# A change to a kernel

A Trainium2 kernel in Tile for eight cores. Each change is traced through the code before it is run; then its result is given, and at the end why.

## The inputs

From the reference program:

~~~python
D_MODEL = 1024
BATCH = 1
SEQ = 256
DEPTH = 2
N_MIXERS = 2
N_HEADS = 16
HEAD_DIM = D_MODEL // N_HEADS
MOBA_BLOCK = 256
MOBA_TOPK = 3
Q_CHUNK = 32
ROPE_THETA = 10000.0
CONV_WIDTH = 3
D_FF = 2816
RMS_EPS = 1e-6
NEG_INF = -1e30
N_CONV_LAYERS = (DEPTH + 1) // 2
N_ATTN_LAYERS = DEPTH // 2
kernel_name = "hybrid_shortconv_moba_convffn"
_drawn_inputs = setup_float32
def setup_float32(seed: int = 0) -> dict:
    key = jax.random.key(0)
    ks = jax.random.split(key, 16)
    D = D_MODEL
    f32 = jnp.float32
    def nrm(k, shape, scale):
        return jax.random.normal(k, shape, dtype=f32) * scale
    return {
        "x": nrm(ks[0], (BATCH, SEQ, D), 1.0),
        "mix_norm": 1.0 + nrm(ks[1], (DEPTH, D), 0.02),
        "sc_w_in": nrm(ks[2], (N_CONV_LAYERS, D, 3 * D), D ** -0.5),
        "sc_w_conv": nrm(ks[3], (N_CONV_LAYERS, CONV_WIDTH, D), CONV_WIDTH ** -0.5),
        "sc_w_out": nrm(ks[4], (N_CONV_LAYERS, D, D), D ** -0.5),
        "moba_w_qkv": nrm(ks[5], (N_ATTN_LAYERS, D, 3 * D), D ** -0.5),
        "moba_w_o": nrm(ks[6], (N_ATTN_LAYERS, D, D), D ** -0.5),
        "ffn_norm": 1.0 + nrm(ks[7], (DEPTH, D), 0.02),
        "ffn_w_up": nrm(ks[8], (DEPTH, D, 2 * D_FF), D ** -0.5),
        "ffn_w_conv": nrm(ks[9], (DEPTH, CONV_WIDTH, 2 * D_FF), CONV_WIDTH ** -0.5),
        "ffn_w_down": nrm(ks[10], (DEPTH, D_FF, D), D_FF ** -0.5),
        "final_norm": 1.0 + nrm(ks[11], (D,), 0.02),
    }
def setup_float32(seed=0):
    import zlib
    import numpy as np
    out = dict(_drawn_inputs(seed))
    spreads = {}
    factors = {'ffn_norm': 3.469, 'final_norm': 2.827}
    for name, (base, spread) in spreads.items():
        noise = np.random.default_rng([zlib.crc32(name.encode()), seed]).standard_normal(out[name].shape)
        drawn = base * np.exp(spread * noise) if base else spread * noise
        out[name] = __import__('jax').numpy.asarray(drawn.astype(out[name].dtype))
    for name, factor in factors.items():
        out[name] = (out[name] * factor).astype(out[name].dtype)
    return out
def setup_inputs():
    return {k: jnp.asarray(v).astype(jnp.bfloat16) for k, v in setup_float32(0).items()}
~~~

## The kernel

This version passes the check below.

~~~python
from contextlib import ExitStack
import numpy as np
import ml_dtypes
import concourse.bass as bass
from concourse import mybir
BF = mybir.dt.bfloat16
F32 = mybir.dt.float32
ACT = mybir.ActivationFunctionType
ALU = mybir.AluOpType
AX = mybir.AxisListType
ENG = mybir.EngineType
D = 1024
S = 256
T = 128
FF = 2816
FO = FF // 8
EPS = 1e-6
ALL8 = ("core_a", "core_b", "hbm")
KT = (128, 128, 96)
def input_shard_spec():
    return {
        "sc_w_out": (None, None, ALL8),
        "sc_w_conv": (None, None, ALL8),
        "ffn_norm": (None, ALL8),
        "moba_w_o": (None, None, ALL8),
        "ffn_w_down": (None, ALL8, None),
    }
def _consts():
    p = np.arange(128)
    mask = np.where(p[None, :] <= p[:, None], 0.0, -1e30).astype(np.float32)
    perm = np.zeros((128, 128), np.float32)
    for i in range(128):
        if (i % 64) < 32:
            perm[i + 32, i] = -1.0
        else:
            perm[i - 32, i] = 1.0
    blk = (p[:, None] % 16 == p[None, :] % 16).astype(np.float32)
    inv = (np.float32(10000.0) ** (-np.arange(32, dtype=np.float32) / np.float32(32))).astype(np.float32)
    ang = np.arange(S, dtype=np.float32)[:, None] * inv[None, :]
    cos = np.cos(ang).astype(np.float32).T[p % 32]
    sin = np.sin(ang).astype(np.float32).T[p % 32]
    return np.concatenate([mask, perm, blk, cos, sin], axis=1).astype(ml_dtypes.bfloat16)
def kernel(tc, ins, outs):
    nc = tc.nc
    pe, ve, sc, gp, sp = nc.tensor, nc.vector, nc.scalar, nc.gpsimd, nc.sync
    out = outs[0]
    cb_d = nc.inline_tensor(_consts(), name="cb_const")
    pid = nc.partition_id()
    with ExitStack() as es:
        wp = es.enter_context(tc.sbuf_pool(name="wp", bufs=1))
        ap = es.enter_context(tc.sbuf_pool(name="ap", bufs=2))
        psP = es.enter_context(tc.psum_pool(name="psP", bufs=5))
        psM = es.enter_context(tc.psum_pool(name="psM", bufs=2))
        psW = es.enter_context(tc.psum_pool(name="psW", bufs=1))
        def W(shape, dt, name):
            return wp.tile(shape, dt, name=name)
        def PS(shape, dt=F32):
            return psP.tile(shape, dt, name="psP")
        def PM(shape, dt=F32):
            return psM.tile(shape, dt, name="psM")
        idt = W([128, 128], BF, "idt")
        ident = idt[:]
        cb = W([128, 896], BF, "cb")
        maskb, perm, cf = cb[:, 0:128], cb[:, 128:256], cb[:, 384:896]
        warm_w = W([128, 512], BF, "warm_w")
        blkf = W([128, 128], F32, "blkf")
        x_sb = W([128, 2, D], BF, "x_sb")
        w_in = [W([128, 8, 128], BF, f"w_in{b}") for b in range(3)]
        w_out = W([128, 8, 128], BF, "w_out")
        w_qkv = [W([128, 8, 128], BF, f"w_qkv{b}") for b in range(3)]
        w_o = W([128, 8, 128], BF, "w_o")
        w_up = [[[W([128, 4, FO], BF, f"w_up{l}{g}{k}") for k in range(2)] for g in range(2)] for l in range(2)]
        w_dn = [[W([128, D], BF, f"w_dn{l}{i}") for i in range(3)] for l in range(2)]
        st0 = W([8, 128], BF, "st0")
        stg = W([3, 128], BF, "stg")
        stc3 = W([3, 128], BF, "stc3")
        stc = W([12, FO], BF, "stc")
        g0T = W([128, 8], F32, "g0T")
        wT = W([128, 6], F32, "wT")
        wC = W([128, 3, 12], F32, "wC")
        gfin = W([128, 128], BF, "gfin")
        dg_sc = W([128, 3, 128], BF, "dg_sc")
        dg = [W([128, 3, 6, 128], BF, f"dg{l}") for l in range(2)]
        onesf = W([128, 128], F32, "onesf")
        onesb = W([128, 128], BF, "onesb")
        expo = W([128, 1], F32, "expo")
        cvb = W([128, 2 + S], BF, "cvb")
        hb = [[W([128, 2, 2 + S], BF, f"hb{l}_{i}") for i in range(3)] for l in range(2)]
        kT = W([128, S], BF, "kT")
        vsb = [W([128, 128], BF, f"vsb{h}") for h in range(2)]
        def G2(shape, dt, name):
            return [W(shape, dt, f"{name}_{h}") for h in range(2)]
        y_s, ev_y = G2([128, T], BF, "y_s"), G2([128, 8, T], BF, "ev_y")
        xg_s = [G2([128, T], BF, f"xg_s{i}") for i in range(3)]
        ev_x = [G2([128, 8, T], BF, f"ev_x{i}") for i in range(3)]
        ss_s = [G2([1, T], F32, f"ss_s{i}") for i in range(3)]
        ev_ss = [G2([8, T], F32, f"ev_ss{i}") for i in range(3)]
        xhi = [G2([128, T], BF, f"xhi{i}") for i in range(3)]
        xlo = [G2([128, T], BF, f"xlo{i}") for i in range(2)]
        ev_x3 = G2([128, 8, 16], BF, "ev_x3")
        p0_s, ev_p0 = G2([128, 8, T], BF, "p0_s"), G2([128, 8, T], BF, "ev_p0")
        o_s, ev_o = G2([128, T], BF, "o_s"), G2([128, 8, T], BF, "ev_o")
        p1_s, ev_p1 = G2([128, D], BF, "p1_s"), G2([128, 8, 128], BF, "ev_p1")
        f_s, ev_f = G2([128, 128], BF, "f_s"), G2([128, D], BF, "ev_f")
        def dep(inst, on):
            tc.add_manual_dep(
                inst.ins, on.ins.name,
                mybir.DependencyInfo(mybir.DependencyClass.Sync, mybir.DependencyReason.DATA), reason="load window",
            )
        def colw(name, l, off, n):
            return ins[name][l, :, bass.ds(pid * n + off, n)].rearrange("(r p) n -> p r n", p=128)
        def first_loads():
            sc.dma_start(out=x_sb[:, 0, :], in_=ins["x"][0, 0:128, :])
            sc.dma_start(out=x_sb[:, 1, :], in_=ins["x"][0, 128:256, :])
            sc.dma_start(out=st0[:], in_=ins["mix_norm"][0, :].rearrange("(r p) -> r p", p=128))
            sc.preload_act_table_set("exp_and_others")
            sp.dma_start(out=w_in[2][:], in_=colw("sc_w_in", 0, 2 * D, 128))
            sp.dma_start(out=stg[2:3, :], in_=ins["mix_norm"][1:2, bass.ds(pid * 128, 128)])
            sp.dma_start(
                out=stc[:],
                in_=ins["ffn_w_conv"].rearrange("l j (g c) -> (l j) g c", g=2)[:, :, bass.ds(pid * FO, FO)],
            )
            for b in (1, 0):
                sp.dma_start(out=w_in[b][:], in_=colw("sc_w_in", 0, b * D, 128))
            sp.dma_start(out=stg[0:2, :], in_=ins["ffn_norm"][:, :])
            sp.dma_start(out=w_out[:], in_=ins["sc_w_out"][0, :, :].rearrange("(p r) n -> p r n", p=128))
        def load_up_piece(l, j, gate):
            g, k = j // 2, j % 2
            d = sp.dma_start(
                out=w_up[l][g][k][:],
                in_=ins["ffn_w_up"][l, 512 * k : 512 * k + 512, bass.ds(pid * FO + g * FF, FO)].rearrange(
                    "(r p) n -> p r n", p=128
                ),
            )
            if gate is not None:
                dep(d, gate)
        def load_dn(l, gate):
            for i in range(3):
                d = sp.dma_start(
                    out=w_dn[l][i][0 : KT[i], :], in_=ins["ffn_w_down"][l, 128 * i : 128 * i + KT[i], :]
                )
                if gate is not None:
                    dep(d, gate)
        def load_qkv(b, gate):
            dep(sp.dma_start(out=w_qkv[b][:], in_=colw("moba_w_qkv", 0, b * D, 128)), gate)
        def load_consts(gate):
            dep(sp.dma_start(out=cb[:], in_=cb_d[:, :]), gate)
        def load_wo(gate):
            dep(sp.dma_start(out=w_o[:], in_=ins["moba_w_o"][0, :, :].rearrange("(p r) n -> p r n", p=128)), gate)
        def load_gfin(gate):
            d = sp.dma_start(
                out=gfin[:],
                in_=ins["final_norm"].rearrange("(q d) -> q d", q=8).unsqueeze(1).broadcast_to([8, 16, 128]),
            )
            dep(d, gate)
        groups = [list(range(8))]
        shared = [t for lst in (ev_y, *ev_x, *ev_ss, ev_x3, ev_p0, ev_o, ev_p1, ev_f) for t in lst]
        cc = es.enter_context(
            tc.collective(replica_groups=groups, shared_outs=[t[:] for t in shared], sems=24)
        )
        slot = iter(range(24))
        def send(dst, src, **kw):
            sem = cc.sems[next(slot)]
            inc = cc.remote_dma_broadcast_einops(dst[:], src, remote_sem=sem, **kw)
            cc.wait_inc(sem, inc, acquire=[dst[:]])
        AG = "R p f -> S p R f"
        AGP = dict(repeat="R (a r) f -> S (R a) r f", sizes={"a": 16, "r": 8})
        ve.memset(warm_w[:], 0.0)
        ve.memset(onesf[:], 1.0)
        ve.memset(onesb[:], 1.0)
        ve.memset(expo[:], -0.5)
        ve.memset(cvb[:, 0:2], 0.0)
        for l in range(2):
            for i in range(3):
                ve.memset(hb[l][i][:, :, 0:2], 0.0)
        def rsq(src, dst, scale=1.0 / D):
            v = ap.tile([128, 1], F32, name="vtmp")
            ve.tensor_scalar(v[:], src, scale, EPS, ALU.mult, ALU.add)
            gp.tensor_tensor(dst, v[:], expo[:], ALU.pow)
        def diag_of(dst, src, pat, m=128):
            gp.affine_select(
                out=dst, in_=src, pattern=pat, compare_op=ALU.is_equal, fill=0.0, base=0, channel_multiplier=-1
            )
        pw = psW.tile([128, 512], F32, name="psW")
        def warm(n):
            for _ in range(n):
                pe.matmul(pw[:], warm_w[:, 0:128], warm_w[:], start=True, stop=True)
        def setup_g0():
            ps = PM([128, 8], BF)
            pe.transpose(ps[:], st0[:], idt[0:8, 0:8])
            ve.tensor_copy(g0T[:], ps[:])
        def setup_gains():
            ps = PM([128, 3], BF)
            pe.transpose(ps[:], stg[:], idt[0:3, 0:3])
            ve.tensor_copy(wT[:, 3:6], ps[:])
        def setup_wc():
            ps = PM([128, 3], BF)
            pe.transpose(ps[:], stc3[:], idt[0:3, 0:3])
            ve.tensor_copy(wT[:, 0:3], ps[:])
        def setup_dgsc():
            diag_of(dg_sc[:], wT[:, 0:3].unsqueeze(2).broadcast_to([128, 3, 128]), [[0, 3], [1, 128]])
        def setup_conv():
            ps = PM([128, 3, 12], BF)
            for i in range(3):
                n = KT[i]
                pe.transpose(ps[0:n, i, :], stc[:, 128 * i : 128 * i + n], idt[0:12, 0:12])
            ve.tensor_copy(wC[:, 0:2, :], ps[:, 0:2, :])
            ve.tensor_copy(wC[0:96, 2, :], ps[0:96, 2, :])
        def setup_diag(l, i):
            n = KT[i]
            diag_of(
                dg[l][0:n, i, :, :], wC[0:n, i, 6 * l : 6 * l + 6].unsqueeze(2).broadcast_to([n, 6, 128]),
                [[0, 6], [1, 128]],
            )
        class Mix:
            def __init__(self, h):
                self.h = h
                self.p = {}
            def sq(self):
                sq = ap.tile([128, D], BF, name="sq")
                self.ss = ap.tile([128, 1], F32, name="ss")
                sc.activation(sq[:], x_sb[:, self.h, :], ACT.Square, accum_out=self.ss[:])
            def pow(self):
                r = ap.tile([128, 1], F32, name="r0")
                rsq(self.ss[:], r[:])
                self.dr = ap.tile([128, 128], BF, name="diagr")
                diag_of(self.dr[:], r[:].broadcast_to([128, 128]), [[1, 128]])
            def rr(self):
                pb = PM([128, 128])
                pe.matmul(pb[:], onesb[:], self.dr[:], start=True, stop=True)
                self.rb = ap.tile([128, 128], F32, name="rb0")
                self.rb2 = ap.tile([128, 128], F32, name="rb2")
                sc.activation(self.rb2[:], pb[:], ACT.Square)
                sc.copy(self.rb[:], pb[:])
            def tr_(self, q):
                if q == 0:
                    self.hT = ap.tile([128, 8, 128], BF, name="hT")
                    self.pt = []
                ps = PS([128, 4, 128], BF)
                for k in range(4):
                    kk = 4 * q + k
                    pe.transpose(ps[:, k, :], x_sb[:, self.h, 128 * kk : 128 * kk + 128], ident)
                self.pt.append(ps)
            def ev(self, q):
                gb = g0T[:, 4 * q : 4 * q + 4].unsqueeze(2).broadcast_to([128, 4, 128])
                ve.tensor_tensor(self.hT[:, 4 * q : 4 * q + 4, :], self.pt[q][:], gb, ALU.mult)
            def mm(self, b):
                self.p[b] = ps = PS([128, 128])
                for k in range(8):
                    pe.matmul(ps[:], w_in[b][:, k, :], self.hT[:, k, :], start=(k == 0), stop=(k == 7))
            def cv(self):
                vv = ap.tile([128, 128], F32, name="vv")
                ve.tensor_tensor(vv[:], self.p[2][:], self.rb2[:], ALU.mult)
                c0 = 2 + T * self.h
                ve.tensor_tensor(cvb[:, c0 : c0 + T], self.p[1][:], vv[:], ALU.mult)
            def conv(self):
                h = self.h
                self.pc = PS([128, 128])
                for j in range(3):
                    pe.matmul(
                        self.pc[:], dg_sc[:, j, :], cvb[:, T * h + j : T * h + j + T], start=(j == 0), stop=(j == 2)
                    )
                self.cr = ap.tile([128, 128], F32, name="cr")
                ve.tensor_tensor(self.cr[:], self.pc[:], self.rb[:], ALU.mult)
            def y(self):
                h = self.h
                i = ve.tensor_tensor(y_s[h][:], self.p[0][:], self.cr[:], ALU.mult)
                send(ev_y[h], y_s[h][:], **AGP)
                return i
        GAIN = (3, 5, 4)
        def emit_x(i, h, ps):
            g = wT[:, GAIN[i] : GAIN[i] + 1]
            inst = ve.tensor_scalar(xg_s[i][h][:], ps[:], g, 0.0, ALU.mult, ALU.add)
            send(ev_x[i][h], xg_s[i][h][:], repeat=AG)
            sq = ap.tile([128, T], BF, name="sqx")
            sc.activation(sq[:], ps[:], ACT.Square)
            return inst, sq, ps
        def ss_x(i, h, st):
            _, sq, ps = st
            pr = PM([1, T])
            pe.matmul(pr[:], onesb[:, 0:1], sq[:], start=True, stop=True)
            inst = sc.copy(ss_s[i][h][:], pr[:])
            send(ev_ss[i][h], ss_s[i][h][:], repeat="R p f -> S (R p) f")
            sc.copy(xhi[i][h][:], ps[:])
            if i < 2:
                ve.tensor_tensor(xlo[i][h][:], ps[:], xhi[i][h][:], ALU.subtract)
            return inst
        def add_res(ps, i, h):
            pe.matmul(ps[:], ident, xhi[i][h][:], start=True, stop=False)
            pe.matmul(ps[:], ident, xlo[i][h][:], start=False, stop=False)
        def r_col(i, h):
            pc = PM([128, 1])
            pe.matmul(pc[:], ev_ss[i][h][:], onesf[0:8, 0:1], start=True, stop=True)
            r = ap.tile([128, 1], F32, name="rcol")
            rsq(pc[:], r[:])
            dr = ap.tile([128, 128], BF, name="diagr")
            diag_of(dr[:], r[:].broadcast_to([128, 128]), [[1, 128]])
            return r, dr
        def r_row(dr):
            pb = PM([128, 128])
            pe.matmul(pb[:], onesb[:], dr[:], start=True, stop=True)
            rb = ap.tile([128, 128], F32, name="rbc")
            sc.copy(rb[:], pb[:])
            return rb
        def s2(h):
            ps = PS([128, T])
            pe.matmul(ps[:], x_sb[:, h, bass.ds(pid * 128, 128)], ident, start=True, stop=False)
            for k in range(8):
                pe.matmul(ps[:], w_out[:, k, :], ev_y[h][:, k, :], start=False, stop=(k == 7))
            return emit_x(0, h, ps)
        class Ffn:
            def __init__(self, l, h, dn):
                self.l, self.h, self.ev = l, h, ev_x[0 if l == 0 else 2][h]
                self.xi = 0 if l == 0 else 2
                self.ps, self.acts, self.pc = {}, [], {}
            def up(self, i, gu):
                n = KT[i]
                if gu == 0:
                    self.ps[i] = PS([128, 2, T])
                ps = self.ps[i]
                for k in range(8):
                    last = pe.matmul(
                        ps[0:n, gu, :], w_up[self.l][gu][k // 4][:, k % 4, 128 * i : 128 * i + n], self.ev[:, k, :],
                        start=(k == 0), stop=(k == 7),
                    )
                return last
            def rc(self):
                self.r, self.dr = r_col(self.xi, self.h)
            def rr(self):
                self.rb = r_row(self.dr)
            def evac(self, i):
                n = KT[i]
                c0 = 2 + T * self.h
                ve.tensor_tensor(
                    hb[self.l][i][0:n, :, c0 : c0 + T], self.ps[i][0:n, :, :],
                    self.rb[0:n, :].unsqueeze(1).broadcast_to([n, 2, T]), ALU.mult,
                )
            def conv(self, i):
                n, h, l = KT[i], self.h, self.l
                pc = PS([128, 2, T])
                for gu in range(2):
                    for j in range(3):
                        pe.matmul(
                            pc[0:n, gu, :], dg[l][0:n, i, 2 * j + gu, 0:n],
                            hb[l][i][0:n, gu, T * h + j : T * h + j + T],
                            start=(j == 0), stop=(j == 2),
                        )
                self.pc[i] = pc
            def gates(self):
                ths, sgs = [], []
                for i in range(3):
                    n, pc = KT[i], self.pc[i]
                    th = ap.tile([128, T], F32, name=f"th{i}")
                    sc.activation(th[0:n, :], pc[0:n, 0, :], ACT.Tanh, scale=0.5)
                    ths.append(th)
                def sg_(i):
                    n, pc = KT[i], self.pc[i]
                    sg = ap.tile([128, T], F32, name=f"sg{i}")
                    ve.scalar_tensor_tensor(sg[0:n, :], ths[i][0:n, :], 1.0, pc[0:n, 0, :], ALU.add, ALU.mult)
                    sgs.append(sg)
                def a_(i):
                    n, pc = KT[i], self.pc[i]
                    a = ap.tile([128, T], BF, name=f"act{i}")
                    ve.scalar_tensor_tensor(a[0:n, :], sgs[i][0:n, :], 0.5, pc[0:n, 1, :], ALU.mult, ALU.mult)
                    self.acts.append(a)
                sg_(0), sg_(1), a_(0), sg_(2), a_(1), a_(2)
            def down(self, q):
                pd = PS([128, 256])
                h = self.h
                if self.l == 0:
                    for m in range(2):
                        for i in range(3):
                            n, c = KT[i], 128 * (2 * q + m)
                            pe.matmul(
                                pd[:, 128 * m : 128 * m + 128], w_dn[0][i][0:n, c : c + 128],
                                self.acts[i][0:n, :], start=(i == 0), stop=(i == 2),
                            )
                else:
                    for i in range(3):
                        n = KT[i]
                        pe.matmul(
                            pd[:], self.acts[i][0:n, :], w_dn[1][i][0:n, 256 * q : 256 * q + 256],
                            start=(i == 0), stop=(i == 2),
                        )
                dst = p0_s[h][:].rearrange("p s t -> p (s t)") if self.l == 0 else p1_s[h][:]
                dst = dst[:, 256 * q : 256 * q + 256]
                last = sc.copy(dst, pd[:]) if q % 2 else ve.tensor_copy(dst, pd[:])
                if q == 3:
                    if self.l == 0:
                        send(ev_p0[h], p0_s[h][:], rearrange="R p S t -> S p R t")
                    else:
                        send(ev_p1[h], p1_s[h][:], rearrange="R (S a) (q d) -> S (q a) R d", sizes={"a": 16, "q": 8})
                return last
        def s4(h):
            ps = PS([128, T])
            add_res(ps, 0, h)
            for k in range(8):
                pe.matmul(ps[:], ident, ev_p0[h][:, k, :], start=False, stop=(k == 7))
            return emit_x(1, h, ps)
        class Attn:
            def __init__(self, h):
                self.h, self.ev = h, ev_x[1][h]
            def qk(self, b):
                p = PS([128, T])
                if b == 0:
                    self.pq = [p]
                else:
                    self.pq.append(p)
                for k in range(8):
                    pe.matmul(p[:], w_qkv[b][:, k, :], self.ev[:, k, :], start=(k == 0), stop=(k == 7))
            def cs(self, b):
                h = self.h
                if b == 0:
                    self.t1 = ap.tile([128, 2, T], BF, name="t1")
                    self.t2 = ap.tile([128, 2, T], BF, name="t2")
                for t, o in ((self.t1, 0), (self.t2, S)):
                    ve.tensor_tensor(t[:, b, :], self.pq[b][:], cf[:, o + T * h : o + T * h + T], ALU.mult)
            def v(self):
                self.pv = PS([128, 128])
                for k in range(8):
                    pe.matmul(self.pv[:], self.ev[:, k, :], w_qkv[2][:, k, :], start=(k == 0), stop=(k == 7))
            def rc(self):
                self.r, self.dr = r_col(1, self.h)
                self.r8 = ap.tile([128, 1], F32, name="r8")
                ve.tensor_scalar(self.r8[:], self.r[:], 0.125, 0.0, ALU.mult, ALU.add)
            def rr(self):
                self.rb = r_row(self.dr)
            def rope(self, b):
                pr = PS([128, T])
                pe.matmul(pr[:], ident, self.t1[:, b, :], start=True, stop=False)
                pe.matmul(pr[:], perm, self.t2[:, b, :], start=False, stop=True)
                if b == 0:
                    self.qT = ap.tile([128, T], BF, name="qT")
                    sc.copy(self.qT[:], pr[:])
                else:
                    self.pr = pr
            def kv(self):
                h = self.h
                ve.tensor_tensor(kT[:, T * h : T * h + T], self.pr[:], self.rb[:], ALU.mult)
            def vs(self):
                sc.activation(vsb[self.h][:], self.pv[:], ACT.Copy, scale=self.r[:])
            def scores(self):
                h = self.h
                nk = T * (h + 1)
                mx = ap.tile([128, 2], F32, name="mx")
                nm = ap.tile([128, 2], F32, name="nm")
                l = ap.tile([128, 2], F32, name="lsum")
                rl = ap.tile([128, 2], F32, name="rl")
                self.P = P = ap.tile([128, 2, S], BF, name="P")
                ss = [PS([128, S]) for _ in range(2)]
                for e in range(2):
                    pe.matmul(
                        ss[e][:, 0:nk], self.qT[64 * e : 64 * e + 64, :], kT[64 * e : 64 * e + 64, 0:nk],
                        start=True, stop=False,
                    )
                    pe.matmul(ss[e][:, T * h : T * h + T], ident, maskb, start=False, stop=True)
                for e in range(2):
                    ve.reduce_max(mx[:, e : e + 1], ss[e][:, 0:nk], axis=AX.X)
                    ve.tensor_scalar(nm[:, e : e + 1], mx[:, e : e + 1], self.r8[:], -1.0, ALU.mult, ALU.mult)
                    sc.activation(
                        P[:, e, 0:nk], ss[e][:, 0:nk], ACT.Exp, bias=nm[:, e : e + 1], scale=self.r8[:],
                        accum_out=l[:, e : e + 1],
                    )
                for e in range(2):
                    ve.reciprocal(rl[:, e : e + 1], l[:, e : e + 1])
                    ve.tensor_scalar(P[:, e, 0:nk], P[:, e, 0:nk], rl[:, e : e + 1], 0.0, ALU.mult, ALU.add)
            def tr(self, e):
                h = self.h
                if e == 0:
                    self.PT = ap.tile([128, 2, 2, 128], BF, name="PT")
                pt = PS([128, 2, 128], BF)
                for kb in range(h + 1):
                    pe.transpose(pt[:, kb, :], self.P[:, e, 128 * kb : 128 * kb + 128], ident)
                (sc.copy if e else ve.tensor_copy)(self.PT[:, e, 0 : h + 1, :], pt[:, 0 : h + 1, :])
            def pv_(self):
                h = self.h
                po = PS([128, 128])
                for e in range(2):
                    for kb in range(h + 1):
                        pe.matmul(
                            po[64 * e : 64 * e + 64, :], vsb[kb][:, 64 * e : 64 * e + 64], self.PT[:, e, kb, :],
                            start=(kb == 0), stop=(kb == h),
                        )
                last = ve.tensor_copy(o_s[h][:], po[:])
                send(ev_o[h], o_s[h][:], **AGP)
                return last
        def s6(h):
            ps = PS([128, T])
            add_res(ps, 1, h)
            for k in range(8):
                pe.matmul(ps[:], w_o[:, k, :], ev_o[h][:, k, :], start=False, stop=(k == 7))
            return emit_x(2, h, ps)
        def s6b(h, st):
            inst = ss_x(2, h, st)
            send(ev_x3[h], xhi[2][h][:].rearrange("p (s a) -> p s a", a=16), rearrange="R p S a -> S p R a")
            return inst
        class Fin:
            def __init__(self, h):
                self.h = h
            def sum(self):
                h = self.h
                self.ps = ps = PS([128, 128])
                pe.matmul(ps[:], ev_x3[h][:].rearrange("p q a -> p (q a)"), ident, start=True, stop=False)
                for k in range(8):
                    pe.matmul(ps[:], ident, ev_p1[h][:, k, :], start=False, stop=(k == 7))
                sq = ap.tile([128, 128], F32, name="sqf")
                self.ss = ap.tile([128, 1], F32, name="ssf")
                sc.activation(sq[:], ps[:], ACT.Square, accum_out=self.ss[:])
            def fin(self):
                h = self.h
                pc = PM([128, 1])
                pe.matmul(pc[:], blkf[:], self.ss[:], start=True, stop=True)
                r = ap.tile([128, 1], F32, name="rfin")
                rsq(pc[:], r[:])
                ve.scalar_tensor_tensor(f_s[h][:], self.ps[:], r[:], gfin[:], ALU.mult, ALU.mult)
                send(ev_f[h], f_s[h][:], repeat="R (q a) d -> S (R a) (q d)", sizes={"a": 16, "q": 8})
                sp.dma_start(out=out[0, T * h : T * h + T, :], in_=ev_f[h][:])
        with tc.manual_schedule(engines={ENG.PE, ENG.Activation, ENG.DVE, ENG.Pool, ENG.SP}):
            first_loads()
            diag_of(ident, onesf[:], [[1, 128]])
            load_up_piece(0, 0, None)
            warm(5)
            A, B = Mix(0), Mix(1)
            A.sq()
            sc.dma_start(out=stc3[:], in_=ins["sc_w_conv"][0, :, :])
            A.tr_(0), A.tr_(1)
            setup_g0()
            A.pow()
            A.ev(0), A.ev(1)
            warm(1)
            B.sq()
            B.tr_(0), B.tr_(1)
            B.ev(0)
            B.pow()
            B.ev(1)
            warm(1)
            A.rr()
            A.mm(2)
            setup_wc()
            setup_dgsc()
            setup_conv()
            A.mm(1)
            B.mm(2)
            A.cv()
            setup_diag(0, 0)
            setup_diag(0, 1)
            B.rr()
            A.conv()
            A.mm(0)
            yA = A.y()
            setup_gains()
            setup_diag(0, 2)
            setup_diag(1, 0)
            for j in range(1, 3):
                load_up_piece(0, j, yA)
            B.mm(1)
            B.cv()
            B.conv()
            B.mm(0)
            warm(2)
            a = s2(0)
            load_up_piece(0, 3, a[0])
            ss_x(0, 0, a)
            yB = B.y()
            load_dn(0, yB)
            setup_diag(1, 1)
            warm(3)
            A, B = Ffn(0, 0, None), Ffn(0, 1, None)
            A.up(0, 0), A.up(1, 0), A.up(2, 0)
            A.rc()
            b = s2(1)
            A.up(0, 1)
            A.rr()
            ssb = ss_x(0, 1, b)
            for i in range(3):
                load_qkv(i, ssb)
            setup_diag(1, 2)
            A.evac(0)
            A.up(1, 1)
            A.up(2, 1)
            A.evac(1), A.evac(2)
            for i in range(3):
                A.conv(i)
            A.gates()
            B.up(0, 0), B.up(1, 0), B.up(2, 0)
            B.rc()
            for q in range(4):
                e = A.down(q)
            load_consts(e), load_wo(e)
            B.up(0, 1), B.rr(), B.up(1, 1)
            B.evac(0), B.evac(1)
            B.up(2, 1)
            B.evac(2)
            a = s4(0)
            sa = ss_x(1, 0, a)
            for j in range(4):
                load_up_piece(1, j, sa)
            for i in range(3):
                B.conv(i)
            B.gates()
            C, D_ = Attn(0), Attn(1)
            C.qk(0)
            C.rc()
            C.cs(0)
            C.qk(1)
            C.cs(1)
            B.down(0), B.down(1)
            C.rope(0)
            C.rope(1)
            C.rr()
            C.kv()
            C.v()
            C.vs()
            C.scores()
            B.down(2), B.down(3)
            ve.tensor_copy(blkf[:], cb[:, 256:384])
            C.tr(0)
            C.tr(1)
            C.pv_()
            b = s4(1)
            ss_x(1, 1, b)
            warm(1)
            a = s6(0)
            sa = s6b(0, a)
            load_dn(1, sa)
            load_gfin(sa)
            D_.qk(0)
            D_.cs(0)
            D_.rc()
            D_.qk(1)
            D_.cs(1)
            D_.v()
            D_.rope(0)
            D_.rope(1)
            D_.rr()
            D_.kv()
            D_.vs()
            D_.scores()
            FA, FB = Fin(0), Fin(1)
            A, B = Ffn(1, 0, None), Ffn(1, 1, None)
            A.up(0, 0), A.up(1, 0)
            A.rc()
            D_.tr(0)
            A.up(2, 0)
            D_.tr(1)
            A.rr()
            D_.pv_()
            A.up(0, 1)
            A.evac(0)
            A.up(1, 1)
            A.evac(1)
            A.up(2, 1)
            A.evac(2)
            for i in range(3):
                A.conv(i)
            A.gates()
            b = s6(1)
            for q in range(4):
                A.down(q)
            s6b(1, b)
            B.up(0, 0), B.up(1, 0)
            B.rc()
            B.up(2, 0)
            FA.sum()
            B.rr()
            B.up(0, 1)
            FA.fin()
            B.evac(0)
            B.up(1, 1), B.up(2, 1)
            B.evac(1), B.evac(2)
            for i in range(3):
                B.conv(i)
            B.gates()
            for q in range(4):
                B.down(q)
            FB.sum()
            FB.fin()
~~~

## The check

Each version is built for the chip and then run in the instruction-level simulator with its race detector on. The run must end, and the outputs must be finite and agree with the reference within bounds. A version can fail by a data race, a semaphore race, a deadlock, NaN or inf, wrong values, a read of memory that it has not written, or a refusal by the build. The simulator fills memory that was never written with NaN and refuses most reads of bytes that still belong to an earlier tile. Tile gives a tile its slot at its first write; tiles of one tag take their slots in the order in which the code first writes them, while other ready work may be reordered; a deadlock over slots is found when the kernel is built. The race detector takes semaphore waits and drains, with what follows from them, as order. Queue order serves between TensorE's matmuls and transposes, except in the row-tile case below; on another engine it does not order a compute instruction's write after an earlier compute instruction's read, whatever the distance. It also counts as data races, when nothing orders them, two engines on one PSUM bank and 32-partition quadrant, reads included; two matmuls from different row tiles of one tiling mode into one bank and quadrant; and two Pool instructions in which different Q7 cores both read or both write the same 16 partitions, the cores being counted from each operand's start partition. A wait on an engine's compute instruction covers its earlier compute instructions. Most reads of SBUF or PSUM bytes last written under another tensor's name are refused, padding included.

## Change 1, to the kernel above

~~~diff
--- before.py
+++ after.py
@@ -49,15 +49,14 @@
     with ExitStack() as es:
         wp = es.enter_context(tc.sbuf_pool(name="wp", bufs=1))
         ap = es.enter_context(tc.sbuf_pool(name="ap", bufs=2))
-        psP = es.enter_context(tc.psum_pool(name="psP", bufs=5))
-        psM = es.enter_context(tc.psum_pool(name="psM", bufs=2))
-        psW = es.enter_context(tc.psum_pool(name="psW", bufs=1))
+        psP = es.enter_context(tc.psum_pool(name="psP", bufs=4))
+        psU = es.enter_context(tc.psum_pool(name="psU", bufs=4))
         def W(shape, dt, name):
             return wp.tile(shape, dt, name=name)
         def PS(shape, dt=F32):
             return psP.tile(shape, dt, name="psP")
-        def PM(shape, dt=F32):
-            return psM.tile(shape, dt, name="psM")
+        def PU(shape, dt=F32):
+            return psU.tile(shape, dt, name="psU")
         idt = W([128, 128], BF, "idt")
         ident = idt[:]
         cb = W([128, 896], BF, "cb")
@@ -181,26 +180,26 @@
             gp.affine_select(
                 out=dst, in_=src, pattern=pat, compare_op=ALU.is_equal, fill=0.0, base=0, channel_multiplier=-1
             )
-        pw = psW.tile([128, 512], F32, name="psW")
-        def warm(n):
+        def warm(n, alloc=PS):
+            pw = alloc([128, 512])
             for _ in range(n):
                 pe.matmul(pw[:], warm_w[:, 0:128], warm_w[:], start=True, stop=True)
         def setup_g0():
-            ps = PM([128, 8], BF)
+            ps = PS([128, 8], BF)
             pe.transpose(ps[:], st0[:], idt[0:8, 0:8])
             ve.tensor_copy(g0T[:], ps[:])
         def setup_gains():
-            ps = PM([128, 3], BF)
+            ps = PS([128, 3], BF)
             pe.transpose(ps[:], stg[:], idt[0:3, 0:3])
             ve.tensor_copy(wT[:, 3:6], ps[:])
         def setup_wc():
-            ps = PM([128, 3], BF)
+            ps = PS([128, 3], BF)
             pe.transpose(ps[:], stc3[:], idt[0:3, 0:3])
             ve.tensor_copy(wT[:, 0:3], ps[:])
         def setup_dgsc():
             diag_of(dg_sc[:], wT[:, 0:3].unsqueeze(2).broadcast_to([128, 3, 128]), [[0, 3], [1, 128]])
         def setup_conv():
-            ps = PM([128, 3, 12], BF)
+            ps = PS([128, 3, 12], BF)
             for i in range(3):
                 n = KT[i]
                 pe.transpose(ps[0:n, i, :], stc[:, 128 * i : 128 * i + n], idt[0:12, 0:12])
@@ -226,7 +225,7 @@
                 self.dr = ap.tile([128, 128], BF, name="diagr")
                 diag_of(self.dr[:], r[:].broadcast_to([128, 128]), [[1, 128]])
             def rr(self):
-                pb = PM([128, 128])
+                pb = PS([128, 128])
                 pe.matmul(pb[:], onesb[:], self.dr[:], start=True, stop=True)
                 self.rb = ap.tile([128, 128], F32, name="rb0")
                 self.rb2 = ap.tile([128, 128], F32, name="rb2")
@@ -245,7 +244,7 @@
                 gb = g0T[:, 4 * q : 4 * q + 4].unsqueeze(2).broadcast_to([128, 4, 128])
                 ve.tensor_tensor(self.hT[:, 4 * q : 4 * q + 4, :], self.pt[q][:], gb, ALU.mult)
             def mm(self, b):
-                self.p[b] = ps = PS([128, 128])
+                self.p[b] = ps = PU([128, 128])
                 for k in range(8):
                     pe.matmul(ps[:], w_in[b][:, k, :], self.hT[:, k, :], start=(k == 0), stop=(k == 7))
             def cv(self):
@@ -277,7 +276,7 @@
             return inst, sq, ps
         def ss_x(i, h, st):
             _, sq, ps = st
-            pr = PM([1, T])
+            pr = PS([1, T])
             pe.matmul(pr[:], onesb[:, 0:1], sq[:], start=True, stop=True)
             inst = sc.copy(ss_s[i][h][:], pr[:])
             send(ev_ss[i][h], ss_s[i][h][:], repeat="R p f -> S (R p) f")
@@ -289,7 +288,7 @@
             pe.matmul(ps[:], ident, xhi[i][h][:], start=True, stop=False)
             pe.matmul(ps[:], ident, xlo[i][h][:], start=False, stop=False)
         def r_col(i, h):
-            pc = PM([128, 1])
+            pc = PS([128, 1])
             pe.matmul(pc[:], ev_ss[i][h][:], onesf[0:8, 0:1], start=True, stop=True)
             r = ap.tile([128, 1], F32, name="rcol")
             rsq(pc[:], r[:])
@@ -297,7 +296,7 @@
             diag_of(dr[:], r[:].broadcast_to([128, 128]), [[1, 128]])
             return r, dr
         def r_row(dr):
-            pb = PM([128, 128])
+            pb = PS([128, 128])
             pe.matmul(pb[:], onesb[:], dr[:], start=True, stop=True)
             rb = ap.tile([128, 128], F32, name="rbc")
             sc.copy(rb[:], pb[:])
@@ -316,7 +315,7 @@
             def up(self, i, gu):
                 n = KT[i]
                 if gu == 0:
-                    self.ps[i] = PS([128, 2, T])
+                    self.ps[i] = PU([128, 2, T])
                 ps = self.ps[i]
                 for k in range(8):
                     last = pe.matmul(
@@ -337,7 +336,7 @@
                 )
             def conv(self, i):
                 n, h, l = KT[i], self.h, self.l
-                pc = PS([128, 2, T])
+                pc = PU([128, 2, T])
                 for gu in range(2):
                     for j in range(3):
                         pe.matmul(
@@ -364,32 +363,31 @@
                     ve.scalar_tensor_tensor(a[0:n, :], sgs[i][0:n, :], 0.5, pc[0:n, 1, :], ALU.mult, ALU.mult)
                     self.acts.append(a)
                 sg_(0), sg_(1), a_(0), sg_(2), a_(1), a_(2)
-            def down(self, q):
-                pd = PS([128, 256])
-                h = self.h
+            def down(self, i):
+                n, h, a = KT[i], self.h, self.acts[i]
+                if i == 0:
+                    self.pd = [PS([128, 256]) for _ in range(4)]
+                dst = p0_s[h][:].rearrange("p s t -> p (s t)") if self.l == 0 else p1_s[h][:]
+                for q in range(4):
+                    pd, c = self.pd[q], 256 * q
+                    if self.l == 0:
+                        for m in range(2):
+                            pe.matmul(
+                                pd[:, 128 * m : 128 * m + 128], w_dn[0][i][0:n, c + 128 * m : c + 128 * m + 128],
+                                a[0:n, :], start=(i == 0), stop=(i == 2),
+                            )
+                    else:
+                        pe.matmul(
+                            pd[:], a[0:n, :], w_dn[1][i][0:n, c : c + 256], start=(i == 0), stop=(i == 2),
+                        )
+                    if i == 2:
+                        last = (sc.copy if q % 2 else ve.tensor_copy)(dst[:, c : c + 256], pd[:])
+                if i < 2:
+                    return None
                 if self.l == 0:
-                    for m in range(2):
-                        for i in range(3):
-                            n, c = KT[i], 128 * (2 * q + m)
-                            pe.matmul(
-                                pd[:, 128 * m : 128 * m + 128], w_dn[0][i][0:n, c : c + 128],
-                                self.acts[i][0:n, :], start=(i == 0), stop=(i == 2),
-                            )
+                    send(ev_p0[h], p0_s[h][:], rearrange="R p S t -> S p R t")
                 else:
-                    for i in range(3):
-                        n = KT[i]
-                        pe.matmul(
-                            pd[:], self.acts[i][0:n, :], w_dn[1][i][0:n, 256 * q : 256 * q + 256],
-                            start=(i == 0), stop=(i == 2),
-                        )
-                dst = p0_s[h][:].rearrange("p s t -> p (s t)") if self.l == 0 else p1_s[h][:]
-                dst = dst[:, 256 * q : 256 * q + 256]
-                last = sc.copy(dst, pd[:]) if q % 2 else ve.tensor_copy(dst, pd[:])
-                if q == 3:
-                    if self.l == 0:
-                        send(ev_p0[h], p0_s[h][:], rearrange="R p S t -> S p R t")
-                    else:
-                        send(ev_p1[h], p1_s[h][:], rearrange="R (S a) (q d) -> S (q a) R d", sizes={"a": 16, "q": 8})
+                    send(ev_p1[h], p1_s[h][:], rearrange="R (S a) (q d) -> S (q a) R d", sizes={"a": 16, "q": 8})
                 return last
         def s4(h):
             ps = PS([128, T])
@@ -421,10 +419,10 @@
                     pe.matmul(self.pv[:], self.ev[:, k, :], w_qkv[2][:, k, :], start=(k == 0), stop=(k == 7))
             def rc(self):
                 self.r, self.dr = r_col(1, self.h)
+            def rr(self):
+                self.rb = r_row(self.dr)
                 self.r8 = ap.tile([128, 1], F32, name="r8")
                 ve.tensor_scalar(self.r8[:], self.r[:], 0.125, 0.0, ALU.mult, ALU.add)
-            def rr(self):
-                self.rb = r_row(self.dr)
             def rope(self, b):
                 pr = PS([128, T])
                 pe.matmul(pr[:], ident, self.t1[:, b, :], start=True, stop=False)
@@ -508,7 +506,7 @@
                 sc.activation(sq[:], ps[:], ACT.Square, accum_out=self.ss[:])
             def fin(self):
                 h = self.h
-                pc = PM([128, 1])
+                pc = PS([128, 1])
                 pe.matmul(pc[:], blkf[:], self.ss[:], start=True, stop=True)
                 r = ap.tile([128, 1], F32, name="rfin")
                 rsq(pc[:], r[:])
@@ -519,7 +517,7 @@
             first_loads()
             diag_of(ident, onesf[:], [[1, 128]])
             load_up_piece(0, 0, None)
-            warm(5)
+            warm(5, PU)
             A, B = Mix(0), Mix(1)
             A.sq()
             sc.dma_start(out=stc3[:], in_=ins["sc_w_conv"][0, :, :])
@@ -527,13 +525,13 @@
             setup_g0()
             A.pow()
             A.ev(0), A.ev(1)
-            warm(1)
+            warm(1, PU)
             B.sq()
             B.tr_(0), B.tr_(1)
             B.ev(0)
             B.pow()
             B.ev(1)
-            warm(1)
+            warm(1, PU)
             A.rr()
             A.mm(2)
             setup_wc()
@@ -559,12 +557,13 @@
             B.mm(0)
             warm(2)
             a = s2(0)
-            load_up_piece(0, 3, a[0])
-            ss_x(0, 0, a)
+            warm(2)
+            ssa = ss_x(0, 0, a)
+            load_up_piece(0, 3, ssa)
             yB = B.y()
             load_dn(0, yB)
             setup_diag(1, 1)
-            warm(3)
+            warm(2)
             A, B = Ffn(0, 0, None), Ffn(0, 1, None)
             A.up(0, 0), A.up(1, 0), A.up(2, 0)
             A.rc()
@@ -582,29 +581,35 @@
             for i in range(3):
                 A.conv(i)
             A.gates()
-            B.up(0, 0), B.up(1, 0), B.up(2, 0)
+            B.up(0, 0)
+            A.down(0)
+            B.up(1, 0)
             B.rc()
-            for q in range(4):
-                e = A.down(q)
+            A.down(1)
+            B.up(2, 0)
+            e = A.down(2)
             load_consts(e), load_wo(e)
             B.up(0, 1), B.rr(), B.up(1, 1)
             B.evac(0), B.evac(1)
             B.up(2, 1)
             B.evac(2)
+            B.conv(0)
             a = s4(0)
+            B.conv(1)
             sa = ss_x(1, 0, a)
             for j in range(4):
                 load_up_piece(1, j, sa)
-            for i in range(3):
-                B.conv(i)
+            B.conv(2)
             B.gates()
             C, D_ = Attn(0), Attn(1)
             C.qk(0)
             C.rc()
+            B.down(0)
             C.cs(0)
             C.qk(1)
             C.cs(1)
-            B.down(0), B.down(1)
+            B.down(1)
+            B.down(2)
             C.rope(0)
             C.rope(1)
             C.rr()
@@ -612,52 +617,55 @@
             C.v()
             C.vs()
             C.scores()
-            B.down(2), B.down(3)
+            warm(1)
+            C.tr(0)
+            warm(1)
+            C.tr(1)
+            b = s4(1)
+            C.pv_()
+            warm(1)
+            ss_x(1, 1, b)
             ve.tensor_copy(blkf[:], cb[:, 256:384])
-            C.tr(0)
-            C.tr(1)
-            C.pv_()
-            b = s4(1)
-            ss_x(1, 1, b)
-            warm(1)
+            warm(2)
             a = s6(0)
+            D_.qk(0)
             sa = s6b(0, a)
             load_dn(1, sa)
             load_gfin(sa)
-            D_.qk(0)
             D_.cs(0)
             D_.rc()
             D_.qk(1)
             D_.cs(1)
+            D_.rope(0)
             D_.v()
-            D_.rope(0)
             D_.rope(1)
             D_.rr()
             D_.kv()
             D_.vs()
-            D_.scores()
             FA, FB = Fin(0), Fin(1)
             A, B = Ffn(1, 0, None), Ffn(1, 1, None)
-            A.up(0, 0), A.up(1, 0)
+            A.up(0, 0)
+            D_.scores()
             A.rc()
+            A.up(1, 0), A.up(2, 0)
+            A.rr()
             D_.tr(0)
-            A.up(2, 0)
+            A.up(0, 1)
             D_.tr(1)
-            A.rr()
+            A.up(1, 1)
             D_.pv_()
-            A.up(0, 1)
             A.evac(0)
-            A.up(1, 1)
             A.evac(1)
             A.up(2, 1)
             A.evac(2)
             for i in range(3):
                 A.conv(i)
             A.gates()
+            A.down(0)
             b = s6(1)
-            for q in range(4):
-                A.down(q)
+            A.down(1)
             s6b(1, b)
+            A.down(2)
             B.up(0, 0), B.up(1, 0)
             B.rc()
             B.up(2, 0)
@@ -671,7 +679,7 @@
             for i in range(3):
                 B.conv(i)
             B.gates()
-            for q in range(4):
-                B.down(q)
+            for i in range(3):
+                B.down(i)
             FB.sum()
             FB.fin()
~~~

### Trace

1. Hunks in order.
 - Pools: `psP` 5 to 4 slots; `psM` (2) and `psW` (1) removed; `psU` with 4 slots added. 4 + 4 = 8 banks.
 - `warm(n, alloc=PS)` now makes a tile `pw` per call instead of one shared tile.
 - `setup_g0`, `setup_gains`, `setup_wc`, `setup_conv`, `Mix.rr`, `ss_x`, `r_col`, `r_row` and `Fin.fin` move from PM to PS.
 - `Mix.mm`, `Ffn.up` and `Ffn.conv` move from PS to PU.
 - `Ffn.down(q)` becomes `down(i)`: four `pd` tiles in PS, contraction chunk outermost, copies and send at i == 2.
 - `Attn`: the `r8` computation moves from `rc` to `rr`.
 - Schedule: warm calls, the gate of `load_up_piece(0, 3, ...)`, and the places of `down`, `conv`, `s4`, `s6`, `tr`, `scores`, `qk` change.

2. Bank space. Each PSUM tile is padded to a bank. The largest is `pw`, 512 fp32 = 2048 bytes, exactly one bank. `psP` 4 + `psU` 4 = 8 banks of 2 KiB, the whole of PSUM per partition. It fits with nothing over.

3. `warm`. Does a tile with no reader hold its slot for ever? Its only accessors are the matmuls, so its release follows them. `warm(5, PU)` takes one PU slot and frees it on the PE. `warm(2)` after `s2(0)` takes a PS slot beside `a`: two held. Closed.

4. Mix stage, PS side. `A.tr_(0)`, `A.tr_(1)` hold 2 tiles; `setup_g0` takes a third and its copy to `g0T` on DVE precedes `A.ev(0)`. Then `B.tr_` takes 2, with A's freed by `A.ev`. `A.rr`, `setup_wc`, `setup_conv` and `A.conv` follow one at a time with copies that depend on nothing later on the PE. At most 4 held at a wait that can end. Closed.

5. Mix stage, PU side. `A.mm(2)`, `A.mm(1)`, `B.mm(2)` hold three; `A.cv()` frees `A.p[2]` and `A.p[1]`; `A.mm(0)` then `A.y()` frees p[0]; `B.mm(1)`, `B.cv()`, `B.mm(0)` follow. Held at most 3. Closed.

6. `Ffn.up` and `Ffn.conv` on PU. `A.up(0..2, 0)` holds 3; the evacs come before `A.conv(i)`, so conv 0 can use the fourth slot and the others those that `A.evac` frees. `B.up(0,0)` is the fourth beside three `pc` tiles; `B.up(1,0)` waits for `A.gates()`, whose ACT and DVE work needs only finished convs. That wait ends. Closed.

7. `down(i)` arithmetic, layer 0. For q = 0, m = 0 and 1, the columns c = 0 and 128 of `w_dn[0][i]` go to `pd[:, 0:128]` and `pd[:, 128:256]`.
 Here a new fact matters: both m groups share one bank, and now they are open together. i = 0, m = 0 has `start`; i = 0, m = 1 also has `start`. By the Trainium skill's PSUM page, the second `first_mm` clears the has_written bits of the whole 2 KiB bank on the quadrants written, the m = 0 columns included. At i = 1, m = 0 (`start=False`) finds its bits clear and overwrites the i = 0 partial sum. In the old code m was the outer loop, so the m = 0 group was finished before m = 1 began. So the m = 0 half of each `pd` would lose the 128-row chunk i = 0: wrong sums in `p0_s`. This is a value fault on a chip, if the program gets there.

8. `down(i)` slots. At i = 0 `self.pd = [PS([128, 256]) for _ in range(4)]`, and the q loop writes all four with `start=True`. That is all 4 slots of `psP`. The only reads are `last = (sc.copy if q % 2 else ve.tensor_copy)(...)`, under `if i == 2`. So no `pd` is released before `down(2)`.

9. What takes a PS tile between `down(0)` and `down(2)`? The first place is:
 `A.down(0)`, `B.up(1, 0)`, `B.rc()`, `A.down(1)`, `B.up(2, 0)`, `e = A.down(2)`.
 `B.rc()` calls `r_col`, whose `pc = PS([128, 1])` is now in the same pool. Its first write is `pe.matmul(pc[:], ev_ss[i][h][:], ...)`. Slots: pd0 to pd3 hold 4 of 4, so `pc` needs a fifth. A slot comes free only with the copy of `pd` in `A.down(2)`, which needs the i = 1 and i = 2 matmuls, written after `B.rc()` on the same PE queue. The PE matmul of `pc` waits for the copy, and the copy waits for PE matmuls behind it. That is a cycle if the written order holds.

10. Can the order give way? The code is inside `with tc.manual_schedule(engines={ENG.PE, ...})`, which lists PE, and its name says that the order on those engines is the written one. The check's general rule allows other ready work to move: with that, the matmuls of `A.down(1)` and `A.down(2)` write tiles that already have slots and could pass `B.rc()`. The printed lines do not define `manual_schedule`, so the cycle is certain only with the written order.

11. Second place: `C.qk(0)` holds a PS tile, `C.rc()` takes one, `B.down(0)` needs 4. `pd[3]` waits for `C.cs(0)`, written later but on DVE; with `cs` needing only `qk(0)` and `cf`, that ends. Then `C.qk(1)` needs a slot before `B.down(1)` and `B.down(2)`: 4 of 4 held, the same cycle.

12. Third place: `A.down(0)`, `b = s6(1)` (a PS tile), `A.down(1)`, `s6b(1, b)` (a PS tile `pr`), `A.down(2)`. The same cycle again. The last, `B.down` in a loop over i, has nothing between and closes.

13. Attention order. `r8` now comes after `r_row` in `rr`; `C.rr()` and `D_.rr()` precede `scores()`, its first reader. `self.r` (tag `rcol`, 2 slots) is read by `rr` and `vs`, both before `A.rc()`. Closed.

14. Other attention slots. D_: `rope(0)`, `v`, `rope(1)`, `rr` hold `pv`, `pr` and `pb` at most, beside an early `pr` that `sc.copy` frees. `scores` takes 2 more with `pv` freed by `vs`. `s4(1)` before `C.pv_()`, then `warm(1)` and `ss_x`: three or four, with readers that need no later PE work. Closed.

15. Gates. `load_up_piece(0, 3, ssa)` waits on an ACT copy that needs `s2(0)` only; its weights are first read in `A.up(0, 1)`, later. `e` is the q = 3 copy, so `load_consts(e)` precedes `C.cs(0)` by the tile dependency. `blkf` is copied from `cb` well before `Fin.fin`. Closed.

16. Weighing. Two faults stand. In the written PE order the fifth PS tile in `B.rc()` waits on `A.down(2)`, a slot cycle that the build meets before any run. If the scheduler instead lifts the later `down` matmuls over the waiting tile, the fault of step 7 still stands on every schedule, since m = 0 and m = 1 open their groups in one bank. A pass is thus very unlikely; with `manual_schedule` naming the PE, the slot deadlock is forecast to come first.

Verdict before the run: it deadlocks (chance of passing: 2 in 100).

### Result

The version deadlocked.

~~~text
concourse.bass_interp.DeadlockException: Deadlock detected!
Tile psP_613 (needed by I-614, InstMatmult from kernel.py::292) is waiting for a slot of tag 'psP' (without tag= or offset=, a tile's tag is its name) of pool 'psP' (bufs=4); all of that tag's slots are held by psP_592, psP_593, psP_594, psP_595.
If the tiles on a line above must be live at the same time, raise bufs= for their tag or give some of them another tag.
Core 0, ins I-617, InstTensorScalarPtr from kernel.py::177 deadlocked waiting for instruction I-614, InstMatmult from kernel.py::292 to complete in instruction I-617
Core 0, ins I-618, InstTensorTensor from kernel.py::178 deadlocked waiting for instruction I-617, InstTensorScalarPtr from kernel.py::177 to complete in instruction I-618
Core 0, ins I-620, InstTensorScalarAffineSelect from kernel.py::180 deadlocked waiting for instruction I-618, InstTensorTensor from kernel.py::178 to complete in instruction I-620
Core 0, ins I-621, InstMatmult from kernel.py::375 deadlocked waiting for instruction I-614, InstMatmult from kernel.py::292 to start in instruction I-621
Core 0, ins I-622, InstMatmult from kernel.py::375 deadlocked waiting for instruction I-621, InstMatmult from kernel.py::375 to start in instruction I-622
Core 0, ins I-623, InstMatmult from kernel.py::375 deadlocked waiting for instruction I-622, InstMatmult from kernel.py::375 to start in instruction I-623
Core 0, ins I-627, InstMatmult from kernel.py::375 deadlocked waiting for instruction I-626, InstMatmul
~~~

## Why change 1 failed

Another version passed the same check. Against the failing version (the hunks that bear on the fault; 2 others are left out):

~~~diff
--- before.py
+++ after.py
@@ -367,25 +367,18 @@
                 n, h, a = KT[i], self.h, self.acts[i]
                 if i == 0:
                     self.pd = [PS([128, 256]) for _ in range(4)]
-                dst = p0_s[h][:].rearrange("p s t -> p (s t)") if self.l == 0 else p1_s[h][:]
+                dst = p0_s[h] if self.l == 0 else p1_s[h]
                 for q in range(4):
                     pd, c = self.pd[q], 256 * q
-                    if self.l == 0:
-                        for m in range(2):
-                            pe.matmul(
-                                pd[:, 128 * m : 128 * m + 128], w_dn[0][i][0:n, c + 128 * m : c + 128 * m + 128],
-                                a[0:n, :], start=(i == 0), stop=(i == 2),
-                            )
-                    else:
-                        pe.matmul(
-                            pd[:], a[0:n, :], w_dn[1][i][0:n, c : c + 256], start=(i == 0), stop=(i == 2),
-                        )
+                    pe.matmul(
+                        pd[:], a[0:n, :], w_dn[self.l][i][0:n, c : c + 256], start=(i == 0), stop=(i == 2),
+                    )
                     if i == 2:
                         last = (sc.copy if q % 2 else ve.tensor_copy)(dst[:, c : c + 256], pd[:])
                 if i < 2:
                     return None
                 if self.l == 0:
-                    send(ev_p0[h], p0_s[h][:], rearrange="R p S t -> S p R t")
+                    send(ev_p0[h], p0_s[h][:], rearrange="R t (S d) -> S t R d", sizes={"d": 128})
                 else:
                     send(ev_p1[h], p1_s[h][:], rearrange="R (S a) (q d) -> S (q a) R d", sizes={"a": 16, "q": 8})
                 return last
@@ -581,10 +574,10 @@
             for i in range(3):
                 A.conv(i)
             A.gates()
+            B.rc()
             B.up(0, 0)
             A.down(0)
             B.up(1, 0)
-            B.rc()
             A.down(1)
             B.up(2, 0)
             e = A.down(2)
@@ -604,10 +597,10 @@
             C, D_ = Attn(0), Attn(1)
             C.qk(0)
             C.rc()
-            B.down(0)
             C.cs(0)
             C.qk(1)
             C.cs(1)
+            B.down(0)
             B.down(1)
             B.down(2)
             C.rope(0)
@@ -661,10 +654,11 @@
             for i in range(3):
                 A.conv(i)
             A.gates()
+            b = s6(1)
+            warm(1)
+            s6b(1, b)
             A.down(0)
-            b = s6(1)
             A.down(1)
-            s6b(1, b)
             A.down(2)
             B.up(0, 0), B.up(1, 0)
             B.rc()
~~~

The message names four holders of tag `psP`, `psP_592` to `psP_595`, and a fifth tile, `psP_613`, needed by I-614. The holders, numbered in a row, are the list `self.pd = [PS([128, 256]) for _ in range(4)]`: `A.down(0)` writes all four, filling `bufs=4`, and their only reader is the copy under `if i == 2`, in `A.down(2)`. Between them stands `B.rc()`, whose `r_col` now has `pc = PS([128, 1])`. I-614 is its matmul, followed by I-617, I-618 and I-620 of `rsq` and `diag_of`.

I-621, the first `A.down(1)` matmul, waits for I-614 "to start": the PE keeps its written order. So `pc` needs a `pd` slot, and every `pd` waits for matmuls queued behind `pc`. The deciding rule, in the message, is that all of the tag's slots are held.

In the passing kernel `down(q)` took one `pd` and copied it at once, and `pc` came from `psM`.

The repair moves `B.rc()` ahead of `A.down(0)`; it also moves `B.down(0)` after `C.cs(1)`, and `s6(1)` with `s6b(1, b)` ahead of `A.down(0)`. No PS tile is then first written while four `pd` are open. This cures the cycle; no slot was added.

On a chip. The build stops while the instructions are being ordered, so no program exists and nothing reaches a chip.

The trace in hindsight. Steps 8 and 9 decided it: four `pd` of four slots, and a fifth tile in `B.rc()`. Step 15 is false in "an ACT copy that needs `s2(0)` only": the copy reads `pr`, written by the `ss_x` matmul over `sq`; its closing stands.

Step 10 rested on the unprinted `manual_schedule`; I-621 waiting on I-614 settles that PE order held. Steps 11 and 12 named two further cycles, not run here; the repair removes both.

Step 7's second fault, also not run, follows from the Trainium skill's PSUM page: a second `first_mm` clears the bits of the whole bank. The passing version lacks it, with one 256-column matmul per `pd` and chunk.

To carry over. When an accumulation is turned so that several PSUM tiles stay open across calls, and other users are merged into the same pool, count the slots at each first write between opening and copying, in the written TensorE order. Also check that no two groups with `start` are open in one bank and quadrant.
